# A change to a kernel

A Trainium2 kernel in raw Bass. Each change is traced through the code before it is run; then its result is given, and at the end why.

## The inputs

From the reference program:

~~~python
D_MODEL = 1024
BATCH = 1
SEQ = 256
DEPTH = 2
N_MEM = 256
EPS = 1e-6
NEG = -1e30
NSA_HEAD_DIM = 64
NSA_HEADS = (D_MODEL // 2) // NSA_HEAD_DIM
NSA_KV_GROUPS = 2
NSA_Q_WIDTH = NSA_HEADS * NSA_HEAD_DIM
NSA_KV_WIDTH = NSA_KV_GROUPS * NSA_HEAD_DIM
L_CMP = 32
D_CMP = 16
CMP_HIDDEN = 2 * NSA_HEAD_DIM
L_SLC = 64
N_SLC_SEL = 16
WINDOW = 512
Q_BLOCK = 128
FORCE_BONUS = 1.0e3
SGU_WIDTH = D_MODEL // 4
SGU_GROUPS = 4
SGU_CHUNK = 128
POOL_WIDTH = D_MODEL // 4
POOL_WINDOWS = (2, 4, 8, 16)
N_BRANCH = 3
IN_SPLITS = (NSA_Q_WIDTH, 6 * NSA_KV_WIDTH, 3 * NSA_HEADS, 2 * SGU_WIDTH, POOL_WIDTH, N_BRANCH * D_MODEL)
IN_WIDTH = NSA_Q_WIDTH + 6 * NSA_KV_WIDTH + 3 * NSA_HEADS + 2 * SGU_WIDTH + POOL_WIDTH + N_BRANCH * D_MODEL
XA_HEADS = 4
XA_HEAD_DIM = 128
XA_WIDTH = XA_HEADS * XA_HEAD_DIM
PEER_HEADS = 8
PEER_KEYS = 128
PEER_EXPERTS = PEER_KEYS * PEER_KEYS
PEER_QDIM = 128
PEER_TOPK = 16
PEER_BLOCK = 128
kernel_name = "hybrid_nsa_sgu_pool_peer_block"
~~~

The reference program's inputs, by name, type and shape:

~~~text
x: float32 [1, 256, 1024]
mem: float32 [1, 256, 1024]
mix_norm: float32 [2, 1024]
w_in: float32 [2, 1024, 5144]
nsa_q_norm: float32 [2, 64]
nsa_k_norm: float32 [2, 3, 64]
cmp_pe: float32 [2, 2, 32, 64]
cmp_w1: float32 [2, 2, 32, 64, 128]
cmp_w2: float32 [2, 2, 128, 64]
sgu_ln_g: float32 [2, 256]
sgu_ln_b: float32 [2, 256]
sgu_w: float32 [2, 4, 128, 128]
sgu_b: float32 [2, 4, 128]
pool_w: float32 [2, 4, 64, 64]
pool_scale: float32 [2, 256]
lift_a: float32 [2, 512, 1024]
lift_b: float32 [2, 256, 1024]
lift_c: float32 [2, 256, 1024]
w_out: float32 [2, 1024, 1024]
xa_norm: float32 [2, 1024]
mem_norm: float32 [2, 1024]
xa_wq: float32 [2, 1024, 512]
xa_wk: float32 [2, 1024, 512]
xa_wv: float32 [2, 1024, 512]
xa_q_norm: float32 [2, 128]
xa_k_norm: float32 [2, 128]
xa_wo: float32 [2, 512, 1024]
ffn_norm: float32 [2, 1024]
peer_wq: float32 [2, 1024, 1024]
peer_keys1: float32 [2, 128, 64]
peer_keys2: float32 [2, 128, 64]
peer_u: float32 [2, 16384, 1024]
peer_v: float32 [2, 16384, 1024]
~~~

## The kernel

This version passes the check below. Parts that the changes do not touch are left out, as marked.

~~~python
from contextlib import ExitStack
import numpy as np
import concourse.bass as bass
from concourse import mybir
F32 = mybir.dt.float32
F32R = mybir.dt.float32r
BF16 = mybir.dt.bfloat16
U32 = mybir.dt.uint32
ALU = mybir.AluOpType
ACT = mybir.ActivationFunctionType
AX = mybir.AxisListType
P = 128
DEPTH, D, S, MEM = 2, 1024, 256, 256
EPS, NEG = 1e-6, -1e30
HEADS, DK, KVG = 8, 64, 2
PAIRS = HEADS // 2
L_CMP, D_CMP, CMP_HID = 32, 16, 128
N_CMP = (S - L_CMP) // D_CMP + 1
NP_ = 16
SGU_W, SGU_G, POOL_W = 256, 4, 256
WINDOWS = (2, 4, 8, 16)
XH, XD = 4, 128
PH, KEYS, TOPK = 8, 128, 16
T = S // P
KD = D // P
COL = 512
LOWEST = -3.0e38
PER_CHUNK = 2
SLOTS = 4
RAW = 4
HELD = RAW * PER_CHUNK
BLOCKS = (["mem_k", "mem_v", "z_q", "z_kv0", "z_kv1", "z_sgu"] + [f"z_m{i}" for i in range(6)]
          + ["lift_b0", "lift_c0", "lift_a0", "lift_b1", "lift_c1", "lift_a1"]
          + ["out0", "out1", "xq", "xo0", "xo1", "pq0", "pq1"])
DEPTH_OF = {"lift_a": 4, "lift_b": 2, "lift_c": 2, "xo": 4}
ROWS = dict(mem_k=("mem", 0), mem_v=("mem", 0), lift_a=("br", 0), lift_b=("br", 4), lift_c=("br", 6), out=("mg", 0),
            xq=("xa", 0), xo=("xo", 0), pq=("fu", 0))
SECOND = ("mg", "fu")
def pieces_of(block):
    return DEPTH_OF.get(block.rstrip("01"), KD)
ORDER = [(b, k) for b in BLOCKS for k in range(pieces_of(b))]
_at = ORDER.index(("out0", 0))
ORDER[_at:_at + 2 * KD] = [(b, 4 * half + k) for half in range(2) for b in ("out0", "out1") for k in range(4)]
PROJ = len(ORDER)
U_PIECES = V_PIECES = KEYS * 2
PIECES = PROJ + U_PIECES + V_PIECES
CHUNKS = PIECES // PER_CHUNK
LAST = {b: ORDER.index((b, pieces_of(b) - 1)) + 1 for b in BLOCKS}
SHARED = PROJ + U_PIECES + V_PIECES // 2
PARITY = {b: i % 2 for i, b in enumerate(BLOCKS)}
assert PROJ % HELD == 0
USES = [(f"mem_T{i}", i) for i in range(4)] + [(f"mix_T{i}", i) for i in range(4)]
USES += [("mk_T0", 0), ("mk_T1", 1), ("zg", 2), ("raw_T0", 0), ("raw_T1", 1), ("kn_T0", 2), ("kn_T1", 3),
         ("q_T0", 0), ("q_T1", 1), ("hid", 2), ("pool_d0", 0), ("pool_d1", 1), ("cmp_k", 2), ("cmp_v", 3),
         ("mixed", 0), ("pool_y", 1), ("kc_T", 2), ("cmp_s", 3)]
UNITS = [(t, br, j) for t in range(T) for br in range(2) for j in range(PAIRS)]
USES += [("s0", 0), ("s1", 1)]
for _u in range(len(UNITS)):
    USES += [(f"p_T{_u}", 2)]
    if _u + 2 < len(UNITS):
        USES += [(f"s{_u + 2}", _u % 2)]
    if _u % PAIRS == 0:
        USES += [(f"o{_u // PAIRS}", 3)]
    USES += {1: [("pc_T", 2)], 2: [("oc0", 2)], 3: [("oc1", 2)]}.get(_u, [])
USES += [("br_T2", 0), ("br_T0", 1), ("br_T1", 2)]
USES += [(f"mg_T{i}", (i + 3) % 4) for i in range(4)] + [(f"xa_T{i}", (i + 3) % 4) for i in range(4)]
USES += [("xq_T0", 0), ("xq_T1", 1)]
XUNITS = [(t, j) for t in range(T) for j in range(XH // 2)]
USES += [("xs0", 0), ("xs1", 1)]
for _u in range(len(XUNITS)):
    USES += [(f"xp_T{_u}", 2)]
    if _u + 2 < len(XUNITS):
        USES += [(f"xs{_u + 2}", _u % 2)]
    if _u % 2 == 0:
        USES += [(f"xo_{_u // 2}", 3)]
USES += [("xo_T0", 0), ("xo_T1", 1)]
USES += [(f"{r}_T{i}", (i + 2) % 4) for r in ("fu", "ff") for i in range(4)]
USES += [(f"pq_T{i}", i) for i in range(4)]
USES += [(f"ps0_{i}", i) for i in range(4)] + [(f"ps1_{i}", i) for i in range(4)]
USES += [("slot_T0", 0), ("slot_T1", 1)]
G_TOK = 8
G_STEPS = S // G_TOK
HALF = KEYS // 2
LOAD_AT, NORM_AT, MEM_AT = HALF + 4, HALF + 12, (HALF + 20, HALF + 28, HALF + 36, HALF + 44)
PARTS = 3
EXP_AT, SLOTS_AT = 52, 56
assert 2 * G_STEPS == HALF
C_MIX, C_XA, C_FFN, C_MEM = 0, 8, 16, 24
C_QN, C_KN, C_XQN, C_XKN, C_PSC, C_SB, C_END = 32, 33, 36, 37, 38, 40, 44
K_ID, K_IO, K_CM, K_CN, K_C1, K_BM, K_I16 = 0, 128, 256, 512, 544, 576, 584
K_END = K_I16 + 16 + 1
OWN = [("memx", T * D), ("xn", T * D), ("mk", T * 512), ("mv", T * 512), ("mkT", XH * MEM), ("zkv", T * 768),
       ("zp", T * POOL_W), ("gates", T * 3072), ("ng", T * 24), ("knd", T * 512), ("KV2", 4 * S), ("blk", 2 * 16 * 32),
       ("w1", 4096), ("w2", 128), ("pe", 32), ("kTm", 2 * 4 * S), ("qT", PAIRS * S), ("ob", T * SGU_W),
       ("vn", T * SGU_W), ("sgw", 512), ("pw", 512), ("keys", 256), ("lnrow", 512), ("zgw", 192), ("tril", 128),
       ("pm", 1536), ("tmp", T * 512), ("cmp", 1024)]
REUSE = {"zq": ("memx", 0), "sg": ("memx", 1024), "rawd": ("mk", 0), "dT": ("mk", 0), "o": ("knd", 0),
         "junk": ("kTm", 0), "merged": ("w1", 0), "xo": ("gates", 4096), "pq": ("gates", 0), "pqT": ("gates", 2048),
         "sring": ("KV2", 0), "pT": ("blk", 0), "yT": ("vn", 0), "vblk": ("lnrow", 0),
         "rout": ("merged", 0), "topi": ("w1", 2048)}
OFF = {}
_o = 0
for _name, _size in OWN:
    OFF[_name] = _o
# ... lines 105 to 108 left out
BIG = KEYS * S
assert _o <= BIG, _o
class Signal:
    def __init__(self, sem, per, primed=0):
        self.sem, self.per, self.primed, self.sent = sem, per, primed, 0
    def value(self, layer, k):
        return layer * self.per + (k + self.primed)
def trunk(nc, x, mem, stream, cols, parb, parr, lnrow, zgw, consts, pm, tril, out):
    ctx = ExitStack()
    with ctx:
        def sb(name, shape, dt=F32):
            return ctx.enter_context(nc.sbuf_tensor(name, shape, dt))
        def sem(name):
            return ctx.enter_context(nc.semaphore(name))
# ... lines 123 to 125 left out
        X = sb("X", [P, T, D])
# ... lines 127 to 144 left out
        st = sb("st", [P, 96])
        tblw = cst[:, K_END - 1:K_END]
        def region(name, size, *dims):
            v = big[:, OFF[name]:OFF[name] + size]
            if not dims:
                return v
            names = "abcde"[:len(dims)]
            return v.rearrange(f"p ({' '.join(names)}) -> p {' '.join(names)}", **dict(zip(names[1:], dims[1:])))
        memx, xn, junk = (region(n, T * D, T, D) for n in ("memx", "xn", "junk"))
        mk, mv, zq, sg, ot, xo, tmp = (region(n, T * 512, T, 512) for n in ("mk", "mv", "zq", "sg", "o", "xo", "tmp"))
        mkT = region("mkT", XH * MEM, XH, MEM)
        zkv = region("zkv", T * 768, T, 6, 128)
        zp = region("zp", T * POOL_W, T, POOL_W)
        gates = region("gates", T * 3072, T, 3072)
        ng = region("ng", T * 24, T, 24)
        rawd = region("rawd", T * 512, T, 4, 2, DK)
        knd = region("knd", T * 512, T, 2, KVG, 2, DK)
        KV2 = region("KV2", 4 * S, 4, S)
        blk = region("blk", 1024, 2, 16, 2, 16)
        w1 = region("w1", 4096, 2, 16, 128)
        w2 = region("w2", 128, 2, DK)
        pe = region("pe", 32, 2, 16)
        kTm = region("kTm", 2 * 4 * S, 2, KVG, 2, S)
        qT = region("qT", PAIRS * S, PAIRS, S)
        sring = region("sring", 1024, 2, 2, 256)
        pT = region("pT", 1024, 2, 4, 128)
        vblk = region("vblk", 512)
        ob, vn = (region(n, T * SGU_W, T, SGU_W) for n in ("ob", "vn"))
        dT = region("dT", T * 512, T, 4, P)
        yT = region("yT", 512, 2, S)
        sgw = region("sgw", 512, SGU_G, P)
        pw = region("pw", 512, 4, P)
        keys = region("keys", 256)
# ... lines 178 to 180 left out
        pmx = region("pm", 1536, 3, 4, P)
        merged = region("merged", T * D, T, D)
        pq = region("pq", T * D, T, D)
        pqT = region("pqT", PH * S, PH, S)
        cm = big[:, OFF["cmp"]:OFF["cmp"] + 1024]
        hidT = cm[:, 0:64].rearrange("p (c g n) -> p c g n", c=2, g=2)
# ... lines 187 to 196 left out
        def rows_of(tag, kt):
            return (h2_hi, h2_lo) if tag in SECOND and kt < KD // 2 else (h_hi, h_lo)
        xqt, xqT = zq, region("qT", XH * S, XH, S)
        experts = big[:, :].rearrange("p (a t) -> p a t", t=S)
        ident = cst[:, K_ID:K_ID + P]
# ... lines 202 to 221 left out
        cia = topi[:, 128:256]
        ssm = st[:, 0:2]
        ssx = st[:, 2:4]
        ssh = st[:, 4:28]
        coef = st[:, 28:36]
        nmx = st[:, 36:40].rearrange("p (r h) -> p r h", r=2)
        bns = st[:, 40:52].rearrange("p (t s) -> p t s", t=2)
        mvr = st[:, 52:56].rearrange("p (t s) -> p t s", t=2)
        xsq = st[:, 90:94]
        ssk = st[:, 56:57]
        cmx = st[:, 58:74]
        sums = st[:, 74:90].rearrange("p (r h) -> p r h", r=2)
        acc = ctx.enter_context(nc.psum_tensor("acc", [P, 4, COL], F32))
        aux = ctx.enter_context(nc.psum_tensor("aux", [P, 4, COL], F32))
        upper = aux[:, 2:4, :].rearrange("p b c -> p (b c)")
        parts_ps = upper[:, 0:PARTS * S].rearrange("p (c t) -> p c t", c=PARTS)
        iota_ps = upper[:, PARTS * S:PARTS * S + P]
        chunk_in = [sem(f"chunk_in{r}") for r in range(RAW)]
# ... lines 240 to 242 left out
        used = sem("used")
        PER = dict(
# ... lines 245 to 249 left out
            mk_mean=1, mk_sqrt=1, mk_n=1,
            zg_split=1, rawd_ready=1, qk_mean=1, qk_sqrt=1, knd_ready=1, qn_ready=1, blk_ready=1,
            hidrep=1, kc_mean=1, kc_sqrt=1, kcd_ready=1,
            sgw_ready=1, ln_mean=1, ln_sqrt=1, vn_ready=1, ob_ready=1,
            cs_ready=1, cs_exp=1, pc_ready=1,
            s_ready=len(UNITS), p_exp=len(UNITS), o_ready=1, merged_ready=2,
            xq_mean=1, xq_sqrt=1, xs_ready=len(XUNITS), xo_ready=1,
            cv_ready=1, w_exp=1, w_ready=1,
            u_out=KEYS, hot_a_made=2 * G_STEPS, hot_b_made=2 * G_STEPS, hot_w_made=2 * G_STEPS, g_full=2 * G_STEPS, g_out=2 * G_STEPS,
            eg_hi=KEYS, eg_ready=KEYS, v_out=1,
            acc_free0=sum(v == 0 for v in PARITY.values()), acc_free1=sum(v == 1 for v in PARITY.values()))
        PRIMED = dict(layer_free=2, u_out=4, g_out=2, acc_free0=1, acc_free1=1)
        sig = {n: Signal(sem(n), per, PRIMED.get(n, 0)) for n, per in PER.items()}
        n_uses = [sum(b == k for _, b in USES) for k in range(4)]
        filled = [Signal(sem(f"aux{b}_filled"), n_uses[b]) for b in range(4)]
        drained = [Signal(sem(f"aux{b}_drained"), n_uses[b], 1) for b in range(4)]
        turn, seen = {}, [0] * 4
        for name, b in USES:
            turn[name] = (b, seen[b])
            seen[b] += 1
        dve_step = sem("dve_step")
        act_step = sem("act_step")
# ... lines 272 to 277 left out
        def bank(name):
            return aux[:, turn[name][0], :]
        class Engine:
            def __init__(self, eng, layer, own=None):
                self.e, self.layer, self.own, self.n, self.ahead = eng, layer, own, 0, 0
            def value(self, s, k):
                return s.value(self.layer, k + self.ahead * s.per)
            def wait(self, name, k=None):
                s = sig[name]
                self.e.wait_ge(s.sem, self.value(s, s.per if k is None else k))
            def wait_filled(self, use):
                b, j = turn[use]
                self.e.wait_ge(filled[b].sem, self.value(filled[b], j + 1))
            def wait_drained(self, use):
                b, j = turn[use]
                self.e.wait_ge(drained[b].sem, self.value(drained[b], j + 1))
            def wait_bank_free(self, use):
                b, j = turn[use]
                self.e.wait_ge(drained[b].sem, self.value(drained[b], j))
            def wait_block(self, block):
                i = BLOCKS.index(block)
                s = sig[f"acc_free{i % 2}"]
                self.e.wait_ge(s.sem, self.value(s, i // 2 + 1))
            def wait_pieces(self, n):
                self.e.wait_ge(used, self.layer * PIECES + (SLOTS + n))
            def settle(self):
                self.e.sem_inc(settled, 1)
            def step(self, ins, name=None, drains=None, block=None):
                if drains is not None:
                    b, j = turn[drains]
                    ins.then_inc(drained[b].sem, 1)
                    drained[b].sent += 1
                    self.wait_drained(drains)
                elif block is not None:
                    s = sig[f"acc_free{BLOCKS.index(block) % 2}"]
                    ins.then_inc(s.sem, 1)
                    s.sent += 1
                    self.wait_block(block)
                elif name is not None:
                    s = sig[name]
                    ins.then_inc(s.sem, 1)
                    s.sent += 1
                    self.e.wait_ge(s.sem, self.value(s, s.sent))
                else:
                    self.n += 1
                    ins.then_inc(self.own, 1)
                    self.e.wait_ge(self.own, self.n)
        def forget(count, *signals):
            for s in signals:
                s.sent -= count
        block = ctx.enter_context(nc.Block())
        @block.sync
        def _(sp):
            with sp.Fori(0, DEPTH * CHUNKS // RAW) as i:
                for r in range(RAW):
                    sp.wait_ge(lo_ready, i * (RAW * PER_CHUNK) + (r + 1) * PER_CHUNK)
                    sp.dma_start(raw[:, r], stream[bass.ds(i * RAW + r, 1)].rearrange(
                        "o p (k c) -> p (o k) c", c=COL)).then_inc(chunk_in[r], 16)
            sp.wait_ge(sig["layer_free"].sem, sig["layer_free"].value(DEPTH, 0))
            sp.dma_start(out.rearrange("(t p) d -> p t d", p=P), X[:]).then_inc(out_done, 16)
            sp.wait_ge(out_done, 16)
# ... lines 339 to 355 left out
        def _(act):
            def load_memory(a, at):
                act.dma_start(memx, mem.rearrange("(t p) d -> p t d", p=P)).then_inc(sig["mem_in"].sem, 16)
                act.dma_start(col[:], cols[at].rearrange("o p c -> p (o c)")).then_inc(sig["mem_in"].sem, 16)
            def memory_hi(a, i):
                a.wait_filled(f"mem_T{i}")
                src = bank(f"mem_T{i}").rearrange("p (k t) -> p k t", t=S)
                for k in range(2):
                    kt = 2 * i + k
                    a.step(nc.scalar.activation(h_hi[:, kt, :], src[:, k, :], ACT.Copy,
                                                scale=col[:, C_MEM + kt:C_MEM + kt + 1]), "mem_hi" if k else None)
# ... lines 367 to 371 left out
            for t in range(T):
                nc.scalar.activation(junk[:, t, :], memx[:, t, :], ACT.Square, accum_out=ssm[:, t:t + 1]).then_inc(mem_sq, 1)
            act.wait_ge(mem_mean, 1)
            nc.scalar.activation(ssm, ssm, ACT.Sqrt).then_inc(mem_sqrt, 1)
# ... lines 376 to 379 left out
            with act.Fori(0, DEPTH) as layer:
                a = Engine(act, layer, act_step)
                done = [0]
                PER_TURN = RAW * PER_CHUNK
                TURNS = CHUNKS // RAW * 16
                def hi_piece(k, turn_value, free_value):
                    act.wait_ge(chunk_in[(k // PER_CHUNK) % RAW], turn_value)
                    act.wait_ge(used, free_value)
                    nc.scalar.activation(w_hi[:, k % SLOTS, :], raw[:, (k // PER_CHUNK) % RAW, k % PER_CHUNK, :],
                                         ACT.Copy).then_inc(hi_ready, 1)
                def hi(n):
                    for _ in range(n):
                        k = done[0]
                        hi_piece(k, layer * TURNS + (k // PER_TURN + 1) * 16, layer * PIECES + (k + 1))
                        done[0] += 1
                        for m in range(5):
                            if done[0] == LAST[f"z_m{m}"] + SLOTS:
                                read_gates(m)
                def read_gates(m):
                    b = f"z_m{m}"
                    a.wait_pieces(LAST[b])
                    for t in range(T):
                        a.step(nc.scalar.activation(gates[:, t, m * COL:(m + 1) * COL], acc[:, PARITY[b] * 2 + t, :],
                                                    ACT.Tanh, scale=0.5), block=b if t == T - 1 else None)
                def hi_T(name, k0, nk, gain=1.0):
                    a.wait_filled(name)
                    src = bank(name).rearrange("p (k t) -> p k t", t=S)
                    for k in range(nk):
                        scale = gain if isinstance(gain, float) else col[:, gain + k:gain + k + 1]
                        a.step(nc.scalar.activation(rows_of(name[:2], k0)[0][:, k0 + k, :], src[:, k, :], ACT.Copy,
                                                    scale=scale), "hi_T" if k == nk - 1 else None)
                def half_squares(n):
                    for t in range(T):
                        a.step(nc.scalar.activation(junk[:, t, 0:COL], X[:, t, n * COL:(n + 1) * COL], ACT.Square,
                                                    accum_out=xsq[:, 2 * n + t:2 * n + t + 1]),
                               "x_sq" if n and t else None)
                def root(v, mean, done_name, k=1):
                    a.wait(mean, k)
                    a.step(nc.scalar.activation(v, v, ACT.Sqrt), done_name)
                hi(SLOTS)
# ... lines 420 to 436 left out
                root(ssh, "qk_mean", "qk_sqrt")
                a.wait_pieces(LAST["z_sgu"])
                for t in range(T):
                    a.step(nc.scalar.activation(sg[:, t, :], acc[:, PARITY["z_sgu"] * 2 + t, :], ACT.Gelu_apprx_tanh),
# ... lines 441 to 478 left out
                for n in range(2):
# ... lines 480 to 482 left out
                        hi(2)
                    a.wait_block(f"out{n}")
                    half_squares(n)
                    hi((3, 2)[n])
                root(ssx, "x_mean", "x_sqrt", 2)
                hi(3)
                root(ssh[:, 0:8], "xq_mean", "xq_sqrt")
                for u, (t, j) in enumerate(XUNITS):
                    a.wait("xs_ready", u + 1)
                    for h in range(2):
                        a.step(nc.scalar.activation(sring[:, u % 2, h, :], bank(f"xs{u}")[:, h * MEM:(h + 1) * MEM],
                                                    ACT.Exp, scale=ssh[:, 4 * t + 2 * j + h:4 * t + 2 * j + h + 1], bias=nmx[:, u % 2, h:h + 1],
                                                    accum_out=sums[:, t, 2 * j + h:2 * j + h + 1]),
                               **(dict(drains=f"xs{u}") if h else {}))
                for i in range(2):
                    hi_T(f"xo_T{i}", 2 * i, 2)
                hi(6)
                for n in range(2):
                    for i in (2 * n, 2 * n + 1):
                        hi_T(f"fu_T{i}", 2 * i, 2, C_FFN + 2 * i)
                    if n == 1:
                        hi(2)
                    a.wait_block(f"xo{n}")
                    half_squares(n)
                    hi((3, 2)[n])
                root(ssx, "x_mean", "x_sqrt", 3)
                for n in range(2):
                    hi((3, 8)[n])
# ... lines 511 to 513 left out
                def key_rows(i, key):
                    at = slice(key, key + 1) if isinstance(i, int) else bass.ds(i * 4 + key, 1)
                    return experts[:, at, :].rearrange("p o t -> p (o t)")
                def key_out(i, key):
                    act.wait_ge(used, layer * PIECES + i * 8 + (PROJ + SLOTS + 2 * (key + 1)))
                    nc.scalar.activation(key_rows(i, key), acc[:, key % 4, 0:S],
                                         ACT.Gelu_apprx_tanh).then_inc(sig["u_out"].sem, 1)
# ... lines 521 to 540 left out
                def key_hi(i, key):
                    act.wait_ge(used, layer * PIECES + i * 8 + (SLOTS + PROJ + U_PIECES + 2 * (key - 1)))
                    nc.scalar.activation(eg[:, key % 2, 0, :], key_rows(i, key), ACT.Copy).then_inc(sig["eg_hi"].sem, 1)
# ... lines 544 to 580 left out
        def _(pe_):
            pe_.sem_inc(used, SLOTS)
            pe_.wait_ge(const_in, 16)
            def memory_T(e, i):
                e.wait("mem_n")
                e.wait_bank_free(f"mem_T{i}")
                for c in range(4):
                    k, t = 2 * i + c // 2, c % 2
                    ins = pe_.transpose(bank(f"mem_T{i}")[:, c * P:(c + 1) * P], memx[:, t, k * P:(k + 1) * P], ident)
                b, _ = turn[f"mem_T{i}"]
                ins.then_inc(filled[b].sem, 1)
                filled[b].sent += 1
# ... lines 593 to 596 left out
            with pe_.Fori(0, DEPTH) as layer:
# ... lines 598 to 600 left out
                def fill(ins, use):
                    b, _ = turn[use]
                    ins.then_inc(filled[b].sem, 1)
                    filled[b].sent += 1
                def transposes(use, sources, waited=False):
                    if not waited:
                        e.wait_bank_free(use)
                    at = 0
                    for src in sources:
                        rows = src.shape[0]
                        ins = pe_.transpose(bank(use)[:, at:at + rows], src, ident[0:rows, 0:rows])
                        at += rows
                    fill(ins, use)
                def rows_T(uses, src, k0=0):
                    for i, use in enumerate(uses):
                        transposes(use, [src[:, t, k * P:(k + 1) * P] for k in (k0 + 2 * i, k0 + 2 * i + 1)
                                         for t in range(T)])
                piece_block = [(b, k, pieces_of(b)) for b, k in ORDER]
                def rows_there(tag, kt):
                    if (tag, kt // 2) not in waited:
                        waited.add((tag, kt // 2))
                        if (tag, kt) == ("br", 6):
                            e.wait("yrows_ready")
                        else:
                            e.wait_drained(f"{tag}_T{kt // 2}")
                def take(n):
                    for _ in range(n):
                        b, k, depth = piece_block[done[0]]
                        if k == 0:
                            i = BLOCKS.index(b)
                            s = sig[f"acc_free{i % 2}"]
                            pe_.wait_ge(s.sem, s.value(layer, i // 2))
                        pe_.wait_ge(lo_ready, layer * PIECES + (HELD + done[0] + 1))
                        slot = done[0] % SLOTS
                        tag, first = ROWS.get(b.rstrip("01"), ("mix", 0))
                        kt = first + k
                        rows_there(tag, kt)
                        r_hi, r_lo = rows_of(tag, kt)
                        for t in range(T):
                            dst = acc[:, PARITY[b] * 2 + t, :]
                            ts = slice(t * P, (t + 1) * P)
                            pe_.matmul(dst, r_hi[:, kt, ts], w_hi[:, slot, :], start=(k == 0), stop=False)
                            pe_.matmul(dst, r_hi[:, kt, ts], w_lo[:, slot, :], start=False, stop=False)
                            ins = pe_.matmul(dst, r_lo[:, kt, ts], w_hi[:, slot, :], start=False, stop=(k == depth - 1))
                        ins.then_inc(used, 1)
                        done[0] += 1
# ... lines 647 to 737 left out
                def scores(u):
                    t, br, j = UNITS[u]
                    w = P * (t + 1)
                    e.wait_bank_free(f"s{u}")
                    fill(pe_.matmul(bank(f"s{u}")[:, 0:2 * w], qT[:, j, t * P:(t + 1) * P], kTm[:, br, j // 2, :, 0:w],
                                    start=True, stop=True), f"s{u}")
# ... lines 744 to 779 left out
                for n in range(2):
                    e.wait("merged_ready", n + 1)
                    rows_T([f"mg_T{i}" for i in (2 * n, 2 * n + 1)], merged, 4 * n)
                    take((8, 10)[n])
                for n in range(2):
                    e.wait_block(f"out{n}")
                    rows_T([f"xa_T{i}" for i in (2 * n, 2 * n + 1)], X, 4 * n)
                    take((3, 7)[n])
                e.wait_block("xq")
                for i in range(2):
                    transposes(f"xq_T{i}", [xqt[:, t, h * XD:(h + 1) * XD] for h in (2 * i, 2 * i + 1) for t in range(T)])
                def xscores(u):
                    t, j = XUNITS[u]
                    e.wait_bank_free(f"xs{u}")
                    for h in range(2):
                        ins = pe_.matmul(bank(f"xs{u}")[:, h * MEM:(h + 1) * MEM], xqT[:, 2 * j + h, t * P:(t + 1) * P],
                                         mkT[:, 2 * j + h, :], start=True, stop=True)
                    fill(ins, f"xs{u}")
                e.wait_drained("xq_T1")
                e.wait_block("mem_v")
                xscores(0)
                xscores(1)
                for u, (t, j) in enumerate(XUNITS):
                    e.wait_drained(f"xs{u}")
                    transposes(f"xp_T{u}", [sring[:, u % 2, h, c * P:(c + 1) * P] for h in range(2) for c in range(2)])
                    if u + 2 < len(XUNITS):
                        xscores(u + 2)
                    e.wait_drained(f"xp_T{u}")
                    use = f"xo_{t}"
                    if j == 0:
                        e.wait_bank_free(use)
                    for h in range(2):
                        for c in range(2):
                            at = (2 * j + h) * XD
                            ins = pe_.matmul(bank(use)[:, at:at + XD], pT[:, u % 2, h * 2 + c, :],
                                             mv[:, c, at:at + XD], start=(c == 0), stop=(c == 1))
                    if j == 1:
                        fill(ins, use)
                e.wait("xo_ready")
                rows_T(["xo_T0", "xo_T1"], xo)
                take(6)
                for n in range(2):
                    e.wait_block(f"xo{n}")
                    rows_T([f"fu_T{i}" for i in (2 * n, 2 * n + 1)], X, 4 * n)
                    take((3, 7)[n])
# ... lines 825 to 829 left out
                e.wait_block("pq1")
                rows_T([f"pq_T{i}" for i in range(4)], pq)
                for i in range(4):
                    e.wait_drained(f"pq_T{i}")
                for t in range(T):
                    for i in range(4):
                        use = f"ps{t}_{i}"
                        e.wait_bank_free(use)
                        for h in range(2):
                            ins = pe_.matmul(bank(use)[:, h * 256:(h + 1) * 256], pqT[:, 2 * i + h, t * P:(t + 1) * P],
                                             keys, start=True, stop=True)
                        fill(ins, use)
                def weights_step(i, s, half):
                    pe_.wait_ge(sig["g_out"].sem, layer * (2 * G_STEPS) + i * 2 + (half * G_STEPS + s + 1))
                    pe_.wait_ge(sig["hot_b_made"].sem, layer * (2 * G_STEPS) + i * 2 + (half * G_STEPS + s + 1))
                    pe_.wait_ge(sig["hot_w_made"].sem, layer * (2 * G_STEPS) + i * 2 + (half * G_STEPS + s + 1))
                    into = aux[:, s, :].rearrange("p (t a) -> p t a", t=G_TOK)
                    for r in range(G_TOK):
                        for c in range(PARTS):
                            ins = pe_.matmul(into[:, r, :], hot_b[:, r, :], hot_w[s][:, r, c, :],
                                             start=(r == 0 and c == 0), stop=(c == PARTS - 1), skip_group_check=True)
                    ins.then_inc(sig["g_full"].sem, 1)
# ... lines 852 to 909 left out
        def _(dve):
            V = nc.vector
            V.memset(zeros[:], 0.0).then_inc(zero_set, 1)
            dve.wait_ge(const_in, 16)
            V.tensor_copy(iota_b[:], iota).then_inc(zero_set, 1)
            V.tensor_copy(ranks[:, :, :, :], iota16.unsqueeze(1).unsqueeze(3).broadcast_to((P, 2, TOPK, PH))).then_inc(zero_set, 1)
            dve.wait_ge(zero_set, 3)
            for n, v in PRIMED.items():
# ... lines 918 to 922 left out
            def memory_rows(d):
                d.wait("mem_in")
                for t in range(T):
                    d.step(V.tensor_scalar(memx[:, t, :], memx[:, t, :], ssm[:, t:t + 1], None, ALU.mult),
                           "mem_n" if t else None)
            def memory_lo(d, i):
                d.wait("mem_hi", i + 1)
                src = bank(f"mem_T{i}").rearrange("p (k t) -> p k t", t=S)
                for k in range(2):
                    kt = 2 * i + k
                    ins = V.scalar_tensor_tensor(out=h_lo[:, kt, :], in0=src[:, k, :], scalar=col[:, C_MEM + kt:C_MEM + kt + 1],
                                                 in1=h_hi[:, kt, :].bitcast(F32), op0=ALU.mult, op1=ALU.subtract)
                    if k:
                        d.step(ins, drains=f"mem_T{i}")
                    else:
                        d.step(ins)
# ... lines 939 to 950 left out
            with dve.Fori(0, DEPTH) as layer:
                d = Engine(dve, layer, dve_step)
                hiT = [0]
                def stt(o, i0, s, i1, op0, op1):
                    return V.scalar_tensor_tensor(out=o, in0=i0, scalar=s, in1=i1, op0=op0, op1=op1)
                def lo_T(name, k0, nk, gain=1.0, src=None):
# ... lines 957 to 961 left out
                    for k in range(nk):
# ... lines 963 to 969 left out
                        else:
                            d.step(ins, name)
                def mean(v, n, name):
                    d.step(V.tensor_scalar(v, v, 1.0 / n, EPS, ALU.mult, ALU.add), name)
                def rows_norm(v, src, dst, name):
                    for t in range(T):
                        d.step(V.tensor_scalar(dst[:, t, :], src[:, t, :], v[:, t:t + 1], None, ALU.mult),
                               name if t == T - 1 else None)
                def read_block(b, dsts, scale=None):
                    d.wait_pieces(LAST[b])
                    n = len(dsts)
                    for i, (t, c0, c1, dst) in enumerate(dsts):
                        src = acc[:, PARITY[b] * 2 + t, c0:c1]
                        ins = V.tensor_copy(dst, src) if scale is None else \
                            V.tensor_scalar(dst, src, scale[:, t:t + 1], None, ALU.mult)
                        d.step(ins, block=b if i == n - 1 else None)
# ... lines 986 to 1149 left out
                def unit_scores(u):
                    t, br, j = UNITS[u]
                    w = P * (t + 1)
                    use = f"s{u}"
                    mask = (cmask[:, P:2 * P] if t == 0 else cmask).unsqueeze(1).broadcast_to((P, 2, w))
                    d.wait_filled(use)
                    d.step(stt(sring[:, u % 2, :, 0:w], bank(use)[:, 0:2 * w].rearrange("p (h s) -> p h s", h=2), DK ** -0.5,
                               mask, ALU.mult, ALU.add), drains=use)
                    d.step(V.tensor_reduce(nmx[:, u % 2, :], sring[:, u % 2, :, 0:w], AX.X, ALU.max, negate=True), "s_ready")
                def combine(use, t, k, weights, first, done=None):
                    d.step(V.reciprocal(coef, weights))
                    d.step(stt(coef, ng[:, t, k:24:3], 1.0, coef, ALU.add, ALU.mult))
                    d.wait_filled(use)
                    dst = (ot if first else tmp)[:, t, :].rearrange("p (h c) -> p h c", h=8)
                    d.step(V.tensor_tensor(dst, bank(use).rearrange("p (h c) -> p h c", h=8),
                                           coef.unsqueeze(2).broadcast_to((P, 8, DK)), ALU.mult), drains=use)
                    if not first:
                        d.step(V.tensor_tensor(ot[:, t, :], ot[:, t, :], tmp[:, t, :], ALU.add), done)
# ... lines 1168 to 1194 left out
                def gate(branch, n, first):
                    b = f"lift_{'abc'[branch]}{n}"
                    d.wait_pieces(LAST[b])
                    gs = slice(branch * D + n * COL, branch * D + (n + 1) * COL)
                    cs = slice(n * COL, (n + 1) * COL)
                    for t in range(T):
                        dst = merged[:, t, cs] if first else tmp[:, t, :]
                        d.step(stt(dst, gates[:, t, gs], 1.0, acc[:, PARITY[b] * 2 + t, :], ALU.add, ALU.mult),
                               block=b if t else None)
                    if not first:
                        d.step(V.tensor_tensor(merged[:, :, cs], merged[:, :, cs], tmp, ALU.add),
                               "merged_ready" if branch == 0 else None)
# ... lines 1207 to 1218 left out
                def add_block(b, n):
                    d.wait_pieces(LAST[b])
                    for t in range(T):
                        v = X[:, t, n * COL:(n + 1) * COL]
                        d.step(V.tensor_tensor(v, v, acc[:, PARITY[b] * 2 + t, :], ALU.add), block=b if t else None)
                def add_rows(block, tag, gain, k):
                    for n in range(2):
                        add_block(f"{block}{n}", n)
                        for i in (2 * n, 2 * n + 1):
                            lo_T(f"{tag}_T{i}", 2 * i, 2, gain + 2 * i)
                    d.wait("x_sq", k)
                    d.step(V.tensor_tensor(ssx, xsq[:, 0:2], xsq[:, 2:4], ALU.add))
                    mean(ssx, D, "x_mean")
                    d.wait("x_sqrt", k)
                    d.step(V.reciprocal(ssx, ssx))
                add_rows("out", "xa", C_XA, 2)
                read_block("xq", [(t, 0, COL, xqt[:, t, :]) for t in range(T)], ssx)
                xqh = xqt.rearrange("p t (h c) -> p (t h) c", c=XD)
                d.step(V.tensor_tensor(tmph, xqh, xqh, ALU.mult))
                d.step(V.tensor_reduce(ssh[:, 0:8], tmph, AX.X, ALU.add))
                mean(ssh[:, 0:8], XD, "xq_mean")
                d.wait("xq_sqrt")
                for i in range(2):
                    use = f"xq_T{i}"
                    d.wait_filled(use)
                    d.step(V.tensor_scalar(xqT[:, 2 * i:2 * i + 2, :], bank(use).rearrange("p (j s) -> p j s", j=2),
                                           col[:, C_XQN:C_XQN + 1], None, ALU.mult), drains=use)
                d.wait("xq_sqrt")
                d.step(V.reciprocal(ssh[:, 0:8], ssh[:, 0:8]))
                d.step(V.tensor_scalar(ssh[:, 0:8], ssh[:, 0:8], XD ** -0.5, None, ALU.mult))
                def x_scores(u):
                    t, j = XUNITS[u]
                    d.wait_filled(f"xs{u}")
                    m = nmx[:, u % 2, :]
                    d.step(V.tensor_reduce(m, bank(f"xs{u}").rearrange("p (h m) -> p h m", h=2), AX.X, ALU.max, negate=True))
                    d.step(V.tensor_tensor(m, m, ssh[:, 4 * t + 2 * j:4 * t + 2 * j + 2], ALU.mult), "xs_ready")
                x_scores(0)
                x_scores(1)
                for u, (t, j) in enumerate(XUNITS):
                    use = f"xp_T{u}"
                    d.wait_filled(use)
                    d.step(V.tensor_copy(pT[:, u % 2], bank(use).rearrange("p (n s) -> p n s", n=4)), drains=use)
                    if u + 2 < len(XUNITS):
                        x_scores(u + 2)
                    if j == 1:
                        d.wait_drained(f"xs{u}")
                        d.step(V.reciprocal(coef[:, 0:4], sums[:, t, 0:4]))
                        d.wait_filled(f"xo_{t}")
                        d.step(V.tensor_tensor(xo[:, t, :].rearrange("p (h c) -> p h c", h=4),
                                               bank(f"xo_{t}").rearrange("p (h c) -> p h c", h=4),
                                               coef[:, 0:4].unsqueeze(2).broadcast_to((P, 4, XD)), ALU.mult),
                               drains=f"xo_{t}")
                sig["xo_ready"].sent += 1
                dve.sem_inc(sig["xo_ready"].sem, 1)
                for i in range(2):
                    lo_T(f"xo_T{i}", 2 * i, 2)
                add_rows("xo", "fu", C_FFN, 3)
                rows_norm(ssx, X, xn, "xn_ready")
                for n in range(2):
                    read_block(f"pq{n}", [(t, 0, COL, pq[:, t, n * COL:(n + 1) * COL]) for t in range(T)], ssx)
                    for i in (2 * n, 2 * n + 1):
                        lo_T(f"ff_T{i}", 2 * i, 2, C_FFN + 2 * i)
                for i in range(4):
                    use = f"pq_T{i}"
                    d.wait_filled(use)
                    d.step(V.tensor_copy(pqT[:, 2 * i:2 * i + 2, :], bank(use).rearrange("p (j s) -> p j s", j=2)), drains=use)
                for t in range(T):
                    for i in range(4):
# ... lines 1287 to 1341 left out
                def tokens(v, i, s):
                    return v[:, bass.ds(i * (2 * G_TOK) + s * G_TOK, G_TOK)]
                def hot_rows(i, s, half):
                    if not isinstance(i, int) or half or s or i:
                        dve.wait_ge(sig["g_full"].sem, layer * (2 * G_STEPS) + i * 2 + (half * G_STEPS + s))
                    V.tensor_tensor(hot_b[:, :, :], iota_ps.unsqueeze(1).broadcast_to((P, G_TOK, KEYS)),
                                    tokens(slot_b, i, s).unsqueeze(2).broadcast_to((P, G_TOK, KEYS)),
                                    ALU.is_equal).then_inc(sig["hot_b_made"].sem, 1)
                def hot_weights(i, s, half):
                    if not isinstance(i, int) or half or s or i:
                        dve.wait_ge(sig["hot_w_made"].sem, layer * (2 * G_STEPS) + i * 2 + (half * G_STEPS + s))
                    V.tensor_tensor(hot_a, iota_ps[:, half * HALF:(half + 1) * HALF].unsqueeze(1).broadcast_to((P, G_TOK, HALF)),
                                    tokens(slot_a, i, s).unsqueeze(2).broadcast_to((P, G_TOK, HALF)),
                                    ALU.is_equal).then_inc(sig["hot_a_made"].sem, 1)
                    dve.wait_ge(sig["hot_a_made"].sem, layer * (2 * G_STEPS) + i * 2 + (half * G_STEPS + s + 1))
                    at = bass.ds(i * (2 * G_TOK) + s * G_TOK, G_TOK)
                    V.tensor_tensor(hot_w[s % 2], hot_a.unsqueeze(2).broadcast_to((P, G_TOK, PARTS, HALF)),
                                    parts_ps[:, :, at].rearrange("p c t -> p t c").unsqueeze(3).broadcast_to(
                                        (P, G_TOK, PARTS, HALF)),
                                    ALU.mult).then_inc(sig["hot_w_made"].sem, 1)
                def weigh(i, s, half):
                    v = experts[:, half * HALF:(half + 1) * HALF, bass.ds(i * (2 * G_TOK) + s * G_TOK, G_TOK)]
                    V.tensor_tensor(v, v, aux[:, s % 2, :].rearrange("p (t a) -> p a t", t=G_TOK),
                                    ALU.mult).then_inc(sig["g_out"].sem, 1)
                def weighted(i, q):
                    src = experts[:, bass.ds(i * 4 + q, 1), :].rearrange("p o t -> p (o t)")
                    dve.wait_ge(sig["eg_hi"].sem, layer * KEYS + i * 4 + (q + 1))
                    V.tensor_tensor(eg[:, q % 2, 1, :], src, eg[:, q % 2, 0, :].bitcast(F32),
                                    ALU.subtract).then_inc(sig["eg_ready"].sem, 1)
# ... lines 1371 to 1460 left out
def layouts(inp):
    def proj(w, n):
        return w[:, n * COL:(n + 1) * COL].reshape(-1, P, COL)
# ... lines 1464 to 1486 left out
    cols[:DEPTH, :, C_QN] = np.tile(inp["nsa_q_norm"], (1, 2))
    cols[:DEPTH, :, C_KN:C_KN + 3] = np.tile(inp["nsa_k_norm"], (1, 1, 2)).transpose(0, 2, 1)
# ... lines 1489 to 1491 left out
    w1 = inp["cmp_w1"].reshape(DEPTH, 2, 16, 2, DK, CMP_HID).transpose(0, 3, 4, 1, 2, 5).reshape(DEPTH, P, -1)
# ... lines 1493 to 1508 left out
_INS = ["x", "mem", "stream", "cols", "parb", "parr", "lnrow", "zgw", "consts", "pm", "tril"]
def kernel(**inputs):
    import concourse.bacc as _bacc
    from concourse.bass_utils import run_bass_kernel_spmd as _run
    arrays = layouts({k: np.asarray(v) for k, v in inputs.items()})
    nc = _bacc.Bacc("TRN2", target_bir_lowering=False, num_devices=1)
    aps = {k: nc.dram_tensor(k + "_dram", arrays[k].shape, mybir.dt.float32, kind="ExternalInput").ap() for k in _INS}
    out = nc.dram_tensor("out_dram", (S, D), mybir.dt.float32, kind="ExternalOutput").ap()
    trunk(nc, out=out, **aps)
    r = _run(nc, [{k + "_dram": arrays[k] for k in _INS}], core_ids=[0])
    return r.results[0]["out_dram"].reshape(1, S, D)
~~~

## The check

Each version is built for the chip and then run in the instruction-level simulator with its race detector on. The run must end, and the outputs must be finite and agree with the reference within bounds. A version can fail by a data race, a semaphore race, a deadlock, NaN or inf, wrong values, a read of memory that it has not written, or a refusal by the build. The simulator fills memory that was never written with NaN and refuses most reads of bytes that still belong to an earlier tile.

## Change 1, to the kernel above

~~~diff
--- before.py
+++ after.py
@@ -66,14 +66,8 @@
 USES += [(f"mg_T{i}", (i + 3) % 4) for i in range(4)] + [(f"xa_T{i}", (i + 3) % 4) for i in range(4)]
 USES += [("xq_T0", 0), ("xq_T1", 1)]
 XUNITS = [(t, j) for t in range(T) for j in range(XH // 2)]
-USES += [("xs0", 0), ("xs1", 1)]
-for _u in range(len(XUNITS)):
-    USES += [(f"xp_T{_u}", 2)]
-    if _u + 2 < len(XUNITS):
-        USES += [(f"xs{_u + 2}", _u % 2)]
-    if _u % 2 == 0:
-        USES += [(f"xo_{_u // 2}", 3)]
-USES += [("xo_T0", 0), ("xo_T1", 1)]
+USES += [(f"xs{u}", u) for u in range(len(XUNITS))] + [(f"xp_T{u}", u) for u in range(len(XUNITS))]
+USES += [("xo_0", 0), ("xo_1", 2), ("xo_T0", 1), ("xo_T1", 3)]
 USES += [(f"{r}_T{i}", (i + 2) % 4) for r in ("fu", "ff") for i in range(4)]
 USES += [(f"pq_T{i}", i) for i in range(4)]
 USES += [(f"ps0_{i}", i) for i in range(4)] + [(f"ps1_{i}", i) for i in range(4)]
@@ -95,7 +89,7 @@
        ("vn", T * SGU_W), ("sgw", 512), ("pw", 512), ("keys", 256), ("lnrow", 512), ("zgw", 192), ("tril", 128),
        ("pm", 1536), ("tmp", T * 512), ("cmp", 1024)]
 REUSE = {"zq": ("memx", 0), "sg": ("memx", 1024), "rawd": ("mk", 0), "dT": ("mk", 0), "o": ("knd", 0),
-         "junk": ("kTm", 0), "merged": ("w1", 0), "xo": ("gates", 4096), "pq": ("gates", 0), "pqT": ("gates", 2048),
+         "junk": ("kTm", 0), "merged": ("w1", 0), "xo": ("gates", 4096), "pq": ("gates", 0), "pqT": ("gates", 2048), "xring": ("gates", 0), "xpT": ("gates", 2048),
          "sring": ("KV2", 0), "pT": ("blk", 0), "yT": ("vn", 0), "vblk": ("lnrow", 0),
          "rout": ("merged", 0), "topi": ("w1", 2048)}
 OFF = {}
@@ -168,6 +162,9 @@
         qT = region("qT", PAIRS * S, PAIRS, S)
         sring = region("sring", 1024, 2, 2, 256)
         pT = region("pT", 1024, 2, 4, 128)
+        xring = region("xring", 2048, 4, 2, MEM)
+        xsquare = region("xring", 1024, T, COL)
+        xpT = region("xpT", 2048, 4, 4, P)
         vblk = region("vblk", 512)
         ob, vn = (region(n, T * SGU_W, T, SGU_W) for n in ("ob", "vn"))
         dT = region("dT", T * 512, T, 4, P)
@@ -230,6 +227,7 @@
         xsq = st[:, 90:94]
         ssk = st[:, 56:57]
         cmx = st[:, 58:74]
+        xmx = st[:, 58:66].rearrange("p (u h) -> p u h", u=4)
         sums = st[:, 74:90].rearrange("p (r h) -> p r h", r=2)
         acc = ctx.enter_context(nc.psum_tensor("acc", [P, 4, COL], F32))
         aux = ctx.enter_context(nc.psum_tensor("aux", [P, 4, COL], F32))
@@ -253,6 +251,7 @@
             sgw_ready=1, ln_mean=1, ln_sqrt=1, vn_ready=1, ob_ready=1,
             cs_ready=1, cs_exp=1, pc_ready=1,
             s_ready=len(UNITS), p_exp=len(UNITS), o_ready=1, merged_ready=2,
+            ssx_ready=1, xq_rows=1, xq_square=1,
             xq_mean=1, xq_sqrt=1, xs_ready=len(XUNITS), xo_ready=1,
             cv_ready=1, w_exp=1, w_ready=1,
             u_out=KEYS, hot_a_made=2 * G_STEPS, hot_b_made=2 * G_STEPS, hot_w_made=2 * G_STEPS, g_full=2 * G_STEPS, g_out=2 * G_STEPS,
@@ -486,12 +485,18 @@
                     hi((3, 2)[n])
                 root(ssx, "x_mean", "x_sqrt", 2)
                 hi(3)
+                a.wait("ssx_ready")
+                a.wait_pieces(LAST["xq"])
+                for t in range(T):
+                    a.step(nc.scalar.activation(xsquare[:, t, :], acc[:, PARITY["xq"] * 2 + t, :], ACT.Square,
+                                                scale=ssx[:, t:t + 1]), "xq_square" if t else None)
                 root(ssh[:, 0:8], "xq_mean", "xq_sqrt")
+                a.step(nc.scalar.activation(st[:, 94:95], st[:, 94:95], ACT.Exp))
                 for u, (t, j) in enumerate(XUNITS):
                     a.wait("xs_ready", u + 1)
                     for h in range(2):
-                        a.step(nc.scalar.activation(sring[:, u % 2, h, :], bank(f"xs{u}")[:, h * MEM:(h + 1) * MEM],
-                                                    ACT.Exp, scale=ssh[:, 4 * t + 2 * j + h:4 * t + 2 * j + h + 1], bias=nmx[:, u % 2, h:h + 1],
+                        a.step(nc.scalar.activation(xring[:, u, h, :], bank(f"xs{u}")[:, h * MEM:(h + 1) * MEM],
+                                                    ACT.Exp, scale=ssh[:, 4 * t + 2 * j + h:4 * t + 2 * j + h + 1], bias=xmx[:, u, h:h + 1],
                                                     accum_out=sums[:, t, 2 * j + h:2 * j + h + 1]),
                                **(dict(drains=f"xs{u}") if h else {}))
                 for i in range(2):
@@ -785,9 +790,12 @@
                     e.wait_block(f"out{n}")
                     rows_T([f"xa_T{i}" for i in (2 * n, 2 * n + 1)], X, 4 * n)
                     take((3, 7)[n])
-                e.wait_block("xq")
-                for i in range(2):
-                    transposes(f"xq_T{i}", [xqt[:, t, h * XD:(h + 1) * XD] for h in (2 * i, 2 * i + 1) for t in range(T)])
+                for t in range(T):
+                    if t == 0:
+                        e.wait("xq_rows")
+                    else:
+                        e.wait_block("xq")
+                    transposes(f"xq_T{t}", [xqt[:, t, h * XD:(h + 1) * XD] for h in range(XH)])
                 def xscores(u):
                     t, j = XUNITS[u]
                     e.wait_bank_free(f"xs{u}")
@@ -795,15 +803,11 @@
                         ins = pe_.matmul(bank(f"xs{u}")[:, h * MEM:(h + 1) * MEM], xqT[:, 2 * j + h, t * P:(t + 1) * P],
                                          mkT[:, 2 * j + h, :], start=True, stop=True)
                     fill(ins, f"xs{u}")
-                e.wait_drained("xq_T1")
-                e.wait_block("mem_v")
-                xscores(0)
-                xscores(1)
-                for u, (t, j) in enumerate(XUNITS):
+                def xprobs(u):
                     e.wait_drained(f"xs{u}")
-                    transposes(f"xp_T{u}", [sring[:, u % 2, h, c * P:(c + 1) * P] for h in range(2) for c in range(2)])
-                    if u + 2 < len(XUNITS):
-                        xscores(u + 2)
+                    transposes(f"xp_T{u}", [xring[:, u, h, c * P:(c + 1) * P] for h in range(2) for c in range(2)])
+                def xvalues(u):
+                    t, j = XUNITS[u]
                     e.wait_drained(f"xp_T{u}")
                     use = f"xo_{t}"
                     if j == 0:
@@ -811,10 +815,19 @@
                     for h in range(2):
                         for c in range(2):
                             at = (2 * j + h) * XD
-                            ins = pe_.matmul(bank(use)[:, at:at + XD], pT[:, u % 2, h * 2 + c, :],
+                            ins = pe_.matmul(bank(use)[:, at:at + XD], xpT[:, u, h * 2 + c, :],
                                              mv[:, c, at:at + XD], start=(c == 0), stop=(c == 1))
                     if j == 1:
                         fill(ins, use)
+                e.wait_block("mem_v")
+                for u in range(len(XUNITS)):
+                    e.wait_drained(f"xq_T{XUNITS[u][0]}")
+                    xscores(u)
+                xprobs(0)
+                for u in range(len(XUNITS)):
+                    if u + 1 < len(XUNITS):
+                        xprobs(u + 1)
+                    xvalues(u)
                 e.wait("xo_ready")
                 rows_T(["xo_T0", "xo_T1"], xo)
                 take(6)
@@ -1230,18 +1243,19 @@
                     d.step(V.tensor_tensor(ssx, xsq[:, 0:2], xsq[:, 2:4], ALU.add))
                     mean(ssx, D, "x_mean")
                     d.wait("x_sqrt", k)
-                    d.step(V.reciprocal(ssx, ssx))
+                    d.step(V.reciprocal(ssx, ssx), "ssx_ready" if k == 2 else None)
                 add_rows("out", "xa", C_XA, 2)
-                read_block("xq", [(t, 0, COL, xqt[:, t, :]) for t in range(T)], ssx)
-                xqh = xqt.rearrange("p t (h c) -> p (t h) c", c=XD)
-                d.step(V.tensor_tensor(tmph, xqh, xqh, ALU.mult))
-                d.step(V.tensor_reduce(ssh[:, 0:8], tmph, AX.X, ALU.add))
+                d.wait_pieces(LAST["xq"])
+                for t in range(T):
+                    d.step(V.tensor_scalar(xqt[:, t, :], acc[:, PARITY["xq"] * 2 + t, :], ssx[:, t:t + 1], None, ALU.mult),
+                           **(dict(block="xq") if t else dict(name="xq_rows")))
+                d.wait("xq_square")
+                d.step(V.tensor_reduce(ssh[:, 0:8], xsquare.rearrange("p t (h c) -> p (t h) c", c=XD), AX.X, ALU.add))
                 mean(ssh[:, 0:8], XD, "xq_mean")
-                d.wait("xq_sqrt")
-                for i in range(2):
-                    use = f"xq_T{i}"
+                for t in range(T):
+                    use = f"xq_T{t}"
                     d.wait_filled(use)
-                    d.step(V.tensor_scalar(xqT[:, 2 * i:2 * i + 2, :], bank(use).rearrange("p (j s) -> p j s", j=2),
+                    d.step(V.tensor_scalar(xqT[:, :, t * P:(t + 1) * P], bank(use).rearrange("p (h s) -> p h s", h=XH),
                                            col[:, C_XQN:C_XQN + 1], None, ALU.mult), drains=use)
                 d.wait("xq_sqrt")
                 d.step(V.reciprocal(ssh[:, 0:8], ssh[:, 0:8]))
@@ -1249,25 +1263,27 @@
                 def x_scores(u):
                     t, j = XUNITS[u]
                     d.wait_filled(f"xs{u}")
-                    m = nmx[:, u % 2, :]
+                    m = xmx[:, u, :]
                     d.step(V.tensor_reduce(m, bank(f"xs{u}").rearrange("p (h m) -> p h m", h=2), AX.X, ALU.max, negate=True))
                     d.step(V.tensor_tensor(m, m, ssh[:, 4 * t + 2 * j:4 * t + 2 * j + 2], ALU.mult), "xs_ready")
-                x_scores(0)
-                x_scores(1)
-                for u, (t, j) in enumerate(XUNITS):
+                def x_probs(u):
                     use = f"xp_T{u}"
                     d.wait_filled(use)
-                    d.step(V.tensor_copy(pT[:, u % 2], bank(use).rearrange("p (n s) -> p n s", n=4)), drains=use)
-                    if u + 2 < len(XUNITS):
-                        x_scores(u + 2)
-                    if j == 1:
-                        d.wait_drained(f"xs{u}")
-                        d.step(V.reciprocal(coef[:, 0:4], sums[:, t, 0:4]))
-                        d.wait_filled(f"xo_{t}")
-                        d.step(V.tensor_tensor(xo[:, t, :].rearrange("p (h c) -> p h c", h=4),
-                                               bank(f"xo_{t}").rearrange("p (h c) -> p h c", h=4),
-                                               coef[:, 0:4].unsqueeze(2).broadcast_to((P, 4, XD)), ALU.mult),
-                               drains=f"xo_{t}")
+                    d.step(V.tensor_copy(xpT[:, u], bank(use).rearrange("p (n s) -> p n s", n=4)), drains=use)
+                for u in range(3):
+                    x_scores(u)
+                x_probs(0)
+                x_scores(3)
+                for u in range(1, 4):
+                    x_probs(u)
+                for t in range(T):
+                    d.wait_drained(f"xs{2 * t + 1}")
+                    d.step(V.reciprocal(coef[:, 0:4], sums[:, t, 0:4]))
+                    d.wait_filled(f"xo_{t}")
+                    d.step(V.tensor_tensor(xo[:, t, :].rearrange("p (h c) -> p h c", h=4),
+                                           bank(f"xo_{t}").rearrange("p (h c) -> p h c", h=4),
+                                           coef[:, 0:4].unsqueeze(2).broadcast_to((P, 4, XD)), ALU.mult),
+                           drains=f"xo_{t}")
                 sig["xo_ready"].sent += 1
                 dve.sem_inc(sig["xo_ready"].sem, 1)
                 for i in range(2):
~~~

### Trace

1. Inventory, in diff order.
 - `USES`: `xs0..3` on aux banks 0..3, `xp_T0..3` on 0..3, `xo_0` on 0, `xo_1` on 2, `xo_T0` on 1, `xo_T1` on 3.
 - `REUSE`: `xring` at gates+0, `xpT` at gates+2048.
 - Views: `xring` (2048 columns), `xsquare` (its first 1024), `xpT` (2048), and `xmx` = `st[:, 58:66]`.
 - Signals `ssx_ready`, `xq_rows`, `xq_square`, one per layer.
 - ACT: squares of the xq block from `acc`, an `Exp` on `st[:, 94:95]`, and exponentials into `xring` with bias `xmx`.
 - PE: `xq_T{t}` now holds four heads of one token tile; `xscores`, `xprobs` and `xvalues` are reordered.
 - DVE: names the reciprocal, scales the rows, reduces `xsquare`, drains `xq_T{t}` by token tile, and reorders scores and probabilities.

2. Bank order. Bank 0 runs `xa_T1`, `xq_T0`, `xs0`, `xp_T0`, `xo_0`, `fu_T2`. Bank 1 runs `xa_T2`, `xq_T1`, `xs1`, `xp_T1`, `xo_T0`, `fu_T3`. Bank 2 runs `xa_T3`, `xs2`, `xp_T2`, `xo_1`, `fu_T0`. Bank 3 runs `xa_T0`, `xs3`, `xp_T3`, `xo_T1`, `fu_T1`. PE issues fills in this order per bank. Each use is drained once: `xs` by ACT, the others by DVE. `wait_bank_free` precedes every new use, so the ACT and DVE increments on one drained semaphore are chained through PE.

3. Do the new signals count correctly? `ssx_ready` is sent only for k == 2, once per layer, and ACT waits for layer+1. `xq_rows` is sent at t=0, and the block release at t=1. `xq_square` is sent at t=1 after the t=0 step has waited on `act_step`. Each matches per=1.

4. Can PE, ACT and DVE deadlock? Up to the end of xq, `take` covers 8+10+3+7 pieces, unchanged. ACT has issued `hi(3)` before waiting for `LAST["xq"]`, and the old code made `xq_mean` depend on the same pieces from the same position. DVE writes row tile 0, then 1, without ACT. PE fills `xq_T0` and `xq_T1`. DVE waits `xq_square`, takes the mean, then drains both transposes. `xscores(0..3)` need those drains, free banks and the `mem_v` block's release, so none needs the square root.

5. Later trips. DVE does `x_scores(0..2)`; ACT exponentiates u=0 and drains `xs0`; PE transposes `xp_T0`; DVE copies it and then does `x_scores(3)`. PE may meanwhile wait in `xprobs(1)` for `xs1`, whose `xs_ready` was sent already. `xprobs(3)` waits for `xs3`, which ACT drains after `x_scores(3)`. That step comes after `x_probs(0)` and waits on the fill of `xs3`, which PE sends before `xprobs(0)`. `xvalues(1)` fills `xo_0` and `xvalues(3)` fills `xo_1`; DVE reads both after copying all four probabilities. No cycle appears.

6. Shapes. `xq_T{t}` receives four 128-column transposes, 512 in total, one bank. The view `p (h s)` with h=4 goes to `xqT[:, :, t*P:(t+1)*P]`, and `xscores` reads head `2*j+h` at those columns. `xprobs` puts h, c in order into `xpT[:, u, h*2+c]`, which is how `xvalues` reads them. `xsquare` squares acc times `ssx`, the rows' own values, reduced to 8 sums ordered t, h. Values agree.

7. Overlays in `gates`. The columns hold gate values until DVE's last `gate` call, which precedes the DVE step that sends `ssx_ready`; ACT writes `xsquare` after that. `xring[0]` overwrites `xsquare` only after `xs_ready`, which follows the DVE reduction. `xring` plus `xpT` end at 4096, where `xo` begins. `pq` and `pqT` are written after `xo_1` is filled, hence after PE has read `xring` and `xpT`. `xmx` shares columns with `cmx`, whose use in the compression branch is earlier in the layer; its exact readers are left out.

8. Can the xq accumulator be reused while ACT reads it? DVE's `block="xq"` frees parity 0 without ACT. The next parity-0 block is `xo1`, taken only after `xo_ready`, which depends on `xq_mean`, hence on `xq_square`. No overwrite occurs.

9. Do ACT and DVE read one `acc` bank at once? ACT waits `LAST["xq"]` and `ssx_ready`; DVE waits the same pieces after its own `ssx_ready`. Both then read bank 0 and bank 1 with nothing between them. The Trainium skill's PSUM page says two engines in the same bank and quadrant collide, reads against reads included. The bytes are not changed, so a detector working on conflicting accesses need not report it. This is a schedule-dependent exposure on the chip and stays open for the simulator.

10. Who writes `st[:, 94:95]`? The added line is `nc.scalar.activation(st[:, 94:95], st[:, 94:95], ACT.Exp)`, input and output the same column. The printed views of `st` end with `xsq = st[:, 90:94]`; `sums` ends at 90, and no printed view reaches 94. `st` comes from `sb("st", [P, 96])`, a plain allocation. DVE's printed initial writes are `zeros`, `iota_b` and `ranks`, for which the `zero_set` count of 3 accounts in full; none is `st`. The diff adds no memset. In layer 0 the Exp therefore reads a column without a visible writer. The kernel has a separate initialised column, `tblw = cst[:, K_END - 1:K_END]`, which the line does not use. Omitted lines of ACT's prologue might write column 94, but nothing printed does.

11. Consequence: the value feeds nothing, so outputs stay finite, yet the read occurs on every schedule, and the check names reads of unwritten memory as failures.

12. Weighing. The read of column 94 in the first layer is certain unless a left-out line fills it. The shared reads of step 9 come slightly earlier but conflict only as bank access. Ordering, banks and values otherwise hold. The forecast is a refusal for a read of never-written SBUF at the table-warming Exp.

Verdict before the run: it reads memory that it has not written, or goes out of bounds (chance of passing: 36 in 100).

### Result

The version failed with a data race.

~~~text
PsumBankConflict: PSUM bank conflict (core 0): Activation READ(acc) and the earlier DVE READ(acc) both use PSUM bank 0, partitions 0-31, and nothing orders them: the earlier instruction is DVE instruction #250 and engine Activation is only synchronized with DVE instructions through #249.
Prior Instruction I-7370 : DVE TensorScalarPtr wait:S[used]>=R[DVE_tmp_7367] out=[dt.float32@big_set:[[32768, 128], [1, 512]]] in=[dt.float32@acc_set:[[2048, 128], [1, 512]], dt.float32@st_set+2:[[96, 128], [1, 1]]] op0=AluOpType.mult reverse0=False op1=AluOpType.bypass reverse1=False apply_transpose=False is_tensor_scalar_addr=False is_scalar_tensor_tensor=False is_tensor_tensor_scan=False negate_second_output=False  update:S[xq_rows]++1
Current Instruction I-1402 : ACT Activation wait:S[used]>=R[Activation_tmp_1396] out=[dt.float32@big_set+9216:[[32768, 128], [1, 512]]] in=[dt.float32@acc_set:[[2048, 128], [1, 512]], 0, dt.float32@st_set+2:[[96, 128], [1, 1]], 0] func=ActivationFunctionType.Square  update:S[act_step]++1
~~~

## Trying a fix

Step 9 found it: the ACT `Square` (I-1402) and the DVE multiply sending `xq_rows` (I-7370) read `acc` bank 0 unordered. The repair must make each square follow DVE's read of its bank. Step 10's uninitialised `st[:, 94:95]` input, not reached yet, is mended too.

~~~diff
--- before.py
+++ after.py
@@ -489,8 +489,12 @@
                 a.wait_pieces(LAST["xq"])
                 for t in range(T):
+                    if t == 0:
+                        a.wait("xq_rows")
+                    else:
+                        a.wait_block("xq")
                     a.step(nc.scalar.activation(xsquare[:, t, :], acc[:, PARITY["xq"] * 2 + t, :], ACT.Square,
                                                 scale=ssx[:, t:t + 1]), "xq_square" if t else None)
                 root(ssh[:, 0:8], "xq_mean", "xq_sqrt")
-                a.step(nc.scalar.activation(st[:, 94:95], st[:, 94:95], ACT.Exp))
+                a.step(nc.scalar.activation(st[:, 94:95], ssx[:, 0:1], ACT.Exp))
                 for u, (t, j) in enumerate(XUNITS):
                     a.wait("xs_ready", u + 1)
~~~

`xq_rows` follows DVE's read of bank 0 and the block release follows its read of bank 1, so each square has its bank alone. DVE reaches both signals without ACT, so no cycle forms, and no count changes. The `Exp` now reads `ssx`, already made and not rewritten before ACT's later signals. What remains is a left-out use of column 94 or of `cmx`, or an overlay fault that the early stop hid; passing is likely. Chance of passing: 84 in 100.

The patched version passed the check.

The pass confirms that the two waits order the reads; nothing was run on a chip. The patch cures the fault, giving up only the overlap of both engines within one bank. "The repair must make each square follow DVE's read of its bank" is too strict: the rule asks for an order between the two reads, in either direction. `a.wait("ssx_ready")` is now redundant. The `Exp` edit was not tested alone, and "uninitialised" guesses at left-out lines. "DVE reaches both signals without ACT" is false: DVE first does `d.wait("x_sqrt", k)`, which ACT sends before its new waits, so no cycle forms.

## Why change 1 failed

The rule comes from the message and the Trainium skill's PSUM page: two engines on one bank and quadrant need an order, reads against reads included. Before the change only DVE read the xq block; its squares came from `xqt`. The page measured ScalarE-read with VectorE-read raising `PSUM_COLLISION` on 20 of 20 executes in its overlapping-stream tests, with readers mostly getting wrong data, so a chip would be exposed as well.

The trace in hindsight. Step 9 found the exact pair, then set it aside: "a detector working on conflicting accesses need not report it". That was assumed; the page that the step cites counts reads against reads. Whether two reads meet on a chip does depend on timing, but the absence of an order, which the message reports, is fixed in the code: after `ssx_ready` neither engine waits for the other before its read.

Step 12 then ranked the `st[:, 94:95]` read first, as certain unless a left-out line fills the column, although the two `acc` reads come before the added `Exp` on ACT and are unordered on every schedule. Step 10's concern was reasonable from the printed lines, but no run brought that read to a verdict: the failing version stopped earlier, and in the patched version the `Exp` reads `ssx[:, 0:1]` and only writes column 94. The bank sequence and the signal counts of steps 2 and 3 recount correctly.

To carry over. When a change gives a second engine its own read of a PSUM block that another engine already reads, look for a wait that orders the two reads in each bank; a shared wait on the producer does not, and read against read still counts.
